# A change to a kernel

A Trainium2 kernel in raw Bass. Each change is traced through the code before it is run; then its result is given, and at the end why.

## The inputs

From the reference program:

~~~python
D_MODEL = 1024
BATCH = 1
SEQ = 512
DEPTH = 2
CHUNK = 64
N_A_LAYERS = DEPTH // 2
N_B_LAYERS = DEPTH - N_A_LAYERS
SSM_EXPAND = 2
D_INNER = SSM_EXPAND * D_MODEL
SSM_HEAD_DIM = 64
SSM_HEADS = D_INNER // SSM_HEAD_DIM
SSM_GROUPS = 8
SSM_HEADS_PER_GROUP = SSM_HEADS // SSM_GROUPS
D_STATE = 128
D_CONV = 4
CONV_DIM = D_INNER + 2 * SSM_GROUPS * D_STATE
D_IN_PROJ = 2 * D_INNER + 2 * SSM_GROUPS * D_STATE + SSM_HEADS
DT_MIN = 1e-3
DT_MAX = 1e-1
SB_HEADS = 16
SB_HEAD_DIM = D_MODEL // SB_HEADS
SB_WIDTH = SB_HEADS * SB_HEAD_DIM
Q_BLOCK = 128
D_FF = 4 * D_MODEL
DEEPNORM_ALPHA = (2 * DEPTH) ** 0.25
DEEPNORM_BETA = (8 * DEPTH) ** -0.25
LN_EPS = 1e-5
RMS_EPS = 1e-5
DEPTH_2 = 1
HEAD_DIM = 64
RWKV_HEADS = 8
RWKV_WIDTH = RWKV_HEADS * HEAD_DIM
ATT_HEADS = 8
ATT_WIDTH = ATT_HEADS * HEAD_DIM
IDX_HEADS = 8
IDX_DIM = 64
DECAY_RANK = 64
AAA_RANK = 64
GATE_RANK = 128
MAX_TOPK = 256
ROPE_THETA = 10000.0
D_FF_2 = ((8 * D_MODEL // 3 + 255) // 256) * 256
def setup_inputs(seed=0):
    out = dict(first_inputs(seed))
    for name, value in second_inputs(seed + 1).items():
        if name != "x":
            out[name + "_2"] = value
    return out
def setup_inputs(seed=0):
    import zlib
    import numpy as np
    out = dict(_drawn_inputs(seed))
    spreads = {}
    factors = {'ssm_conv_b': 2.854, 'k_k_2': 46.237, 'k_a_2': 2.833, 'lnx_g_2': 3.516, 'lnx_b_2': 24.234}
    for name, (base, spread) in spreads.items():
        noise = np.random.default_rng([zlib.crc32(name.encode()), seed]).standard_normal(out[name].shape)
        drawn = base * np.exp(spread * noise) if base else spread * noise
        out[name] = __import__('jax').numpy.asarray(drawn.astype(out[name].dtype))
    for name, factor in factors.items():
        out[name] = (out[name] * factor).astype(out[name].dtype)
    return out
~~~

## The kernel

This version passes the check below. Parts that the changes do not touch are left out, as marked.

~~~python
import itertools
import math
from contextlib import ExitStack
import numpy as np
import concourse.bass as bass
from concourse import mybir
F32 = mybir.dt.float32
F32R = mybir.dt.float32r
ALU = mybir.AluOpType
ACT = mybir.ActivationFunctionType
AX_X = mybir.AxisListType.X
P = 128
SEQ = 512
# ... lines 14 to 30 left out
SSM_GROUPS = 8
# ... lines 32 to 45 left out
NHEAD = 8
# ... lines 47 to 61 left out
class Gemm:
    def __init__(self, kit, w, k_tiles, c0, cols, feature, k_from=0, banks=BANKS):
        self.kit, self.feature, self.banks = kit, feature, banks
        self.chunk0, self.tile0, self.phase0 = len(kit.chunks), kit.tiles, kit.phase_tile0
        self.parts = []
# ... lines 67 to 82 left out
    def tensor(self, pe, x, after=None, norm=None):
        kit = self.kit
# ... lines 85 to 100 left out
    def part(self, pe, x, i, tile, n, blocks):
        kit = self.kit
        tiles = n // P if self.feature else NT
        for b, (k0, nk) in enumerate(blocks):
            pe.wait_ge(kit.chunk_split, i + b + 1)
            w = kit.split_ring[(i + b) % SPLIT]
            for m in range(tiles):
                t = tile + m
                if b == 0 and t - self.phase0 >= self.banks:
                    pe.wait_ge(kit.tile_free, t - self.banks + 1)
                out = kit.psum[:, (t - self.phase0) % self.banks, 0:WIDE if self.feature else n]
                for k in range(nk):
                    xk = x(k0 + k)
                    pairs = ((w.high, xk.high), (w.low, xk.high), (w.high, xk.low))
                    for q, (wp, xp) in enumerate(pairs):
                        first = b == 0 and k == 0 and q == 0
                        last = b == len(blocks) - 1 and k == nk - 1 and q == 2
                        if self.feature:
                            mm = pe.matmul(out, wp[:, k, m * P:(m + 1) * P], xp, start=first, stop=last)
                        else:
                            mm = pe.matmul(out, xp[:, m * P:(m + 1) * P], wp[:, k, 0:n], start=first, stop=last)
                if b == len(blocks) - 1:
                    mm.then_inc(kit.tile_ready, 1)
                elif m == tiles - 1:
                    mm.then_inc(kit.part_used, 1)
                yield
# ... lines 127 to 133 left out
        kit = self.kit
# ... lines 135 to 161 left out
    def halves(self, pe, x, n, blocks, norm):
        kit = self.kit
        half = SEQ // 2
        for s in range(2):
            norm.wait_read(pe, 2 * s + 1)
            cols = slice(s * half, (s + 1) * half)
            for b, (k0, nk) in enumerate(blocks):
# ... lines 169 to 172 left out
                for m in range(n // P):
# ... lines 174 to 177 left out
                    for k in range(nk):
                        xk = x(k0 + k)
                        for q, (wp, xp) in enumerate(((w.high, xk.high), (w.low, xk.high), (w.high, xk.low))):
                            first = b == 0 and k == 0 and q == 0
                            last = b == len(blocks) - 1 and k == nk - 1 and q == 2
# ... lines 183 to 198 left out
class Project:
    def __init__(self, kit, w, k_tiles, k_from=0):
        self.kit = kit
# ... lines 202 to 224 left out
        kit = self.kit
# ... lines 226 to 237 left out
    def tensor(self, pe, x, before=None, norm=None):
        kit = self.kit
# ... lines 240 to 251 left out
        for t in range(NT):
            for n in range(2):
                for b, (k0, nk) in enumerate(self.tail):
# ... lines 255 to 261 left out
                    last = b == len(self.tail) - 1
# ... lines 263 to 276 left out
        self.eng, self.sem, self.n = eng, sem, 0
# ... lines 278 to 287 left out
class Kit:
# ... lines 289 to 291 left out
        self.psum = self.tensor_psum("psum", [P, BANKS, WIDE])
# ... lines 293 to 310 left out
    def tensor_sb(self, name, shape, dtype=F32):
        return self.ctx.enter_context(self.nc.sbuf_tensor(name, shape, dtype))
    def split_chunks(self, pool, upto):
        for i in range(self.split_done, min(upto, len(self.chunks))):
            _, _, nk, _, n = self.chunks[i]
# ... lines 316 to 325 left out
    def tensor_psum(self, name, shape):
        return self.ctx.enter_context(self.nc.psum_tensor(name, shape, F32))
# ... lines 328 to 331 left out
    def sem(self, name):
        return self.ctx.enter_context(self.nc.semaphore(name))
# ... lines 334 to 345 left out
class Norm:
    def __init__(self, kit, m, gemm, alpha, mode, eps, gain=None, final=None):
        self.kit, self.m, self.gemm, self.alpha, self.mode, self.gain = kit, m, gemm, alpha, mode, gain
# ... lines 349 to 404 left out
    def inverse(self, dve, step, t, root):
        m = self.m
        dve.wait_ge(self.s_std, self.root0 + self.roots * t + root + 1)
        r, w, ms = m.rstd[:, t:t + 1], m.std[:, t:t + 1], m.ms[:, t:t + 1]
        step(dve.reciprocal(r, w))
        step(dve.tensor_scalar(w, r, r, ms, ALU.mult, ALU.mult))
        step(dve.tensor_scalar(w, w, -0.5, 1.5, ALU.mult, ALU.add))
        step(dve.tensor_scalar(r, r, w, None, ALU.mult))
        return r
    def vector(self, dve):
        m = self.m
        step = self.kit.vector_chain(dve)
# ... lines 417 to 478 left out
    def rows(self, act, gain, bias=None):
        act.dma_start(self.m.rows[:, 0, :], gain.partition_broadcast(P)).then_inc(self.s_rows, 16)
        if bias is not None:
            act.dma_start(self.m.rows[:, 1, :], bias.partition_broadcast(P)).then_inc(self.s_rows, 16)
def project_norm(nc, kit, m, w, k_tiles, x, alpha, tag, gain=None, mode="ln", eps="ln", late=False):
# ... lines 484 to 497 left out
    kit.norm = norm
    return tensor, vector, scalar, gpsimd
def cut_pair_masks(kit, m, pool):
    cut = Chain(pool, m.pair_masks_cut)
# ... lines 502 to 505 left out
        part = m.pair_mask[:, n, :].rearrange("p (q h r) -> p q h r", h=2, r=b)[:, :, half, :]
        lo = 0 if n == 0 else b
        cut(pool.memset(part, 1.0))
        cut(pool.affine_select(out=part, in_=part, compare_op=ALU.is_ge, fill=0.0, base=-lo,
                               pattern=[[-2 * b, P // (2 * b)], [0, b]], channel_multiplier=1))
        cut(pool.affine_select(out=part, in_=part, compare_op=ALU.is_ge, fill=0.0, base=lo + b - 1,
                               pattern=[[2 * b, P // (2 * b)], [0, b]], channel_multiplier=-1))
def mlp(nc, kit, m, w1, w2, tag, mode="ln", eps="ln", gain=None):
# ... lines 514 to 516 left out
    before = kit.norm
# ... lines 518 to 529 left out
    def scalar(act):
        norm.rows(act, *m.ln_rows[tag])
# ... lines 532 to 544 left out
        step = kit.vector_chain(dve)
# ... lines 546 to 559 left out
    kit.norm = norm
# ... lines 561 to 569 left out
def setup(nc, kit, m, a):
# ... lines 571 to 576 left out
    def gpsimd(pool):
        base = Chain(pool, s_base)
        fills = [(m.ident, 0.0), (m.ones, 1.0), (m.upper, 1.0), (m.upper_strict, 1.0),
# ... lines 580 to 585 left out
        cut = Chain(pool, s_sel)
        cut.mark(pool.affine_select(out=m.ident[:, :], in_=m.ident[:, :], compare_op=ALU.not_equal, fill=1.0, base=0,
# ... lines 588 to 590 left out
    def scalar(act):
        for n in range(2 * NT):
            act.wait_ge(s_tr, n + 1)
            t, j = n // 2, n % 2
            act.activation(m.xin.high[:, 4 * j:4 * j + 4, t * P:(t + 1) * P],
                           kit.psum[:, n % 4, :].rearrange("p (q c) -> p q c", q=4), ACT.Copy).then_inc(s_high, 1)
        act.wait_ge(s_tr, 2 * NT + 1)
        nrow = sum(n for _, n in ROWS)
        act.activation(m.par_cols[:, 0, 0:nrow], kit.psum[:, 4, 0:nrow], ACT.Copy)
        act.activation(m.par_cols[:, 1, :], kit.psum[:, 4, P:2 * P], ACT.Copy)
    def tensor(pe):
        pe.wait_ge(s_sel, 1)
        for n in range(2 * NT):
# ... lines 604 to 608 left out
            for q in range(4):
                mm = pe.transpose(kit.psum[:, n % 4, q * P:(q + 1) * P], m.h[:, t, (4 * j + q) * P:(4 * j + q + 1) * P],
                                  m.ident[:, :])
            mm.then_inc(s_tr, 1)
        pe.wait_ge(s_par, 16 * (len(ROWS) + 4))
        nrow = sum(n for _, n in ROWS)
        pe.transpose(kit.psum[:, 4, 0:nrow], m.par_rows[0:nrow, 0, :], m.ident[0:nrow, 0:nrow])
        pe.transpose(kit.psum[:, 4, P:2 * P], m.par_rows[:, 1, :], m.ident[:, :]).then_inc(s_tr, 1)
# ... lines 617 to 625 left out
def more_constants(kit, m, pool):
    cut = Chain(pool, m.constants_cut)
    for t, sign, b in ((m.upper, 1, 0), (m.upper_strict, 1, -1), (m.neg_lower, -1, 0)):
        cut.mark(pool.affine_select(out=t[:, :], in_=t[:, :], compare_op=ALU.is_ge, fill=0.0, base=b,
                                    pattern=[[sign, P]], channel_multiplier=-sign))
    cut(pool.tensor_scalar(m.ident_r, m.ident, 1.0, 0.0, ALU.mult, ALU.add))
# ... lines 632 to 635 left out
def mamba_in(nc, kit, m, a):
# ... lines 637 to 652 left out
    def tensor(pe):
        def turn(j):
            for n in range(4 * j, 4 * j + 4):
# ... lines 656 to 660 left out
                for c in range(NT):
                    mm = pe.transpose(kit.psum[:, BK + n % 2, c * P:(c + 1) * P], tile(n)[:, c * P:(c + 1) * P],
                                      m.ident[:, :])
                mm.then_inc(s_tr, 1)
        g.tensor(pe, m.x_tile, after=lambda j: turn(j - 1) if j >= 1 else None)
# ... lines 666 to 673 left out
    def vector(dve):
        step = kit.vector_chain(dve)
        for n in range(XBC_TILES):
# ... lines 677 to 682 left out
            for d in (1, 2):
                step(dve.scalar_tensor_tensor(out=acc[:, d:], in0=ps[:, :SEQ - d], scalar=w[3 - d], in1=acc[:, d:],
                                              op0=ALU.mult, op1=ALU.add))
            dve.scalar_tensor_tensor(out=acc[:, 3:], in0=ps[:, :SEQ - 3], scalar=w[0], in1=acc[:, 3:],
# ... lines 687 to 695 left out
        step(dve.scalar_tensor_tensor(out=m.dt[:, :, :], in0=m.dt_raw[:, :, :], scalar=0.0, in1=m.dt_abs[:, :, :],
                                      op0=ALU.max, op1=ALU.add))
# ... lines 698 to 705 left out
    def scalar(act):
        def turned(n):
# ... lines 708 to 710 left out
            act.activation(dst, kit.psum[:, BK + n % 2, :].rearrange("p (c d) -> p c d", c=NT), ACT.Copy).then_inc(s_tf, 1)
# ... lines 712 to 716 left out
        act.activation(m.head_rows[:, 1, :], m.head_rows[:, 1, :], ACT.Exp).then_inc(s_exp, 1)
        act.wait_ge(s_abs, 1)
        act.activation(m.dt_abs[:, :, :], m.dt_abs[:, :, :], ACT.Exp, scale=-1.0).then_inc(s_exp, 1)
        act.wait_ge(s_exp, 2)
        act.activation(m.dt_abs[:, :, :], m.dt_abs[:, :, :], ACT.Ln, bias=m.one).then_inc(s_exp, 1)
        act.wait_ge(s_cs, 1)
        cs, end = kit.psum[:, 6, 0:P], kit.psum[:, 7, 0:P]
        act.activation(m.ncs[:, :, :].rearrange("p a b -> p (a b)"), cs, ACT.Copy, scale=-1.0)
        act.activation(m.ecs[:, :, :].rearrange("p a b -> p (a b)"), cs, ACT.Exp)
        act.activation(m.eend[:, :, :].rearrange("p a b -> p (a b)"), end, ACT.Exp).then_inc(s_cr, 1)
        act.wait_ge(s_sum, 1)
        act.activation(m.wend[:, :, :], m.wend[:, :, :], ACT.Exp).then_inc(s_we, 1)
# ... lines 729 to 733 left out
def mamba_scan(nc, kit, m, a):
# ... lines 735 to 741 left out
    STEPS = NT * SSM_GROUPS
    GW = HPG * 64
# ... lines 744 to 747 left out
    def tensor(pe):
        def first(i):
# ... lines 750 to 782 left out
        for i in range(STEPS + 2):
            if i < STEPS:
                first(i)
            if i >= 2:
                second(i - 2)
    def scalar(act):
        for i in range(STEPS):
# ... lines 790 to 793 left out
            for r in range(HPG):
                h = g * HPG + r
                ins = act.activation(m.decay[:, i % 3, r, :], kit.psum[:, 2 + i % 2, r * P:(r + 1) * P], ACT.Exp,
                                     bias=m.ncs[:, c, h:h + 1])
            ins.then_inc(s_e, 1)
    def gpsimd(pool):
# ... lines 800 to 814 left out
        for i in range(STEPS):
            weigh(i)
            skip(i)
    def vector(dve):
# ... lines 819 to 845 left out
        for i in range(STEPS + 1):
            if i < STEPS:
# ... lines 848 to 851 left out
def mamba_gate(nc, kit, m, a):
# ... lines 853 to 860 left out
    GW = D_INNER // SSM_GROUPS
    def tensor(pe):
        g.tensor(pe, m.x_tile)
        for n in range(X_TILES):
# ... lines 865 to 870 left out
            for c in range(NT):
                mm = pe.transpose(kit.psum[:, n % 4, c * P:(c + 1) * P], m.y[:, c, n * P:(n + 1) * P], m.ident[:, :])
            mm.then_inc(s_tr, 1)
    def scalar(act):
        act.dma_start(m.h, a["x"].rearrange("b (t p) d -> (b p) t d", p=P)).then_inc(m.h_landed, 16)
        for n in range(g.count):
# ... lines 877 to 880 left out
            if n % NT == NT - 1:
                j = n // NT
                act.wait_ge(s_ss, j + 1)
                act.activation(m.gstd[:, :, 2 * j:2 * j + 2], m.gss[:, :, 2 * j:2 * j + 2], ACT.Sqrt, bias=m.eps["rms"],
                               scale=1.0 / GW).then_inc(s_std, 1)
        for n in range(X_TILES):
            act.wait_ge(s_tr, n + 1)
            act.activation(m.y_tile(n).high, kit.psum[:, n % 4, :], ACT.Copy, scale=m.col("norm_w", n))\
               .then_inc(s_yhigh, 1)
    def vector(dve):
        step = kit.vector_chain(dve)
        def norm(j):
            dve.wait_ge(s_std, j + 1)
            r = m.gstd[:, :, 2 * j:2 * j + 2]
            step(dve.reciprocal(r, r))
# ... lines 896 to 898 left out
        for n in range(g.count):
# ... lines 900 to 906 left out
            for q in range(2):
                yq = y[:, q * GW:(q + 1) * GW]
                step(dve.tensor_tensor_reduce(out=m.sq_tmp[:, 0:GW], in0=yq, in1=yq, scale=1.0, scalar=0.0,
# ... lines 910 to 921 left out
def sb_project(nc, kit, m, a):
# ... lines 923 to 925 left out
    before = kit.norm
# ... lines 927 to 930 left out
    def scalar(act):
        for g, dst in ((gq, m.qF), (gk, m.kF)):
            for n in range(g.count):
                ps = g.wait_tile(act, n)
                act.activation(dst[:, n, :], ps, ACT.Copy, scale=HD ** -0.5 if g is gq else 1.0)\
                   .then_inc(kit.tile_free, 1)
        for n in range(gv.count):
            ps = gv.wait_tile(act, n)
            act.activation(m.vTok[:, n % NT, (n // NT) * WIDE:(n // NT + 1) * WIDE], ps, ACT.Copy)\
# ... lines 940 to 943 left out
def sb_attend(nc, kit, m, a):
# ... lines 945 to 958 left out
    SPANS = [(2, 896, 384, (2, 3)), (1, 512, 384, (1,)), (0, 0, 512, (0,))]
    NS = len(SPANS)
    def bank(h, b, q=None):
        n, c = BANK[b]
        c += (0 if q is None else q - b * P)
        return kit.psum[:, 3 * (h % 2) + n, c:BANK[b][1] + SEQ - b * P]
    def packed(buf, h, b, q=None):
        c = START[b] + (0 if q is None else q - b * P)
        return buf[:, h % 2, c:START[b] + SEQ - b * P]
    def own_queries(buf, h, n):
        _, c, w, blocks = SPANS[n]
# ... lines 970 to 972 left out
    def later(h, b, q=None):
        c = {1: 0, 0: 2 * P}[b]
        return m.later[:, h % 2, c + (0 if q is None else q - (b + 1) * P):c + SEQ - (b + 1) * P]
    def rows(h):
        return slice((h % 2) * 64, (h % 2) * 64 + 64)
    def tensor(pe):
        def logits(h):
            for n, (_, _, _, blocks) in enumerate(SPANS):
                if h >= 2:
                    pe.wait_ge(s_w, NS * (h - 2) + n + 1)
                for b in blocks:
                    mm = pe.matmul(bank(h, b), m.kF[rows(h), h // 2, b * P:(b + 1) * P], m.qF[rows(h), h // 2, b * P:],
                                   start=(b != 3), stop=True, skip_group_check=True)
                mm.then_inc(s_z, 1)
        def exponents(h):
            for n, (_, _, _, blocks) in enumerate(SPANS):
                pe.wait_ge(s_lo, NS * h + n + 1)
                for b in blocks:
# ... lines 991 to 995 left out
                    elif b < 2:
# ... lines 997 to 1000 left out
        def out(h):
            if h >= 2:
                pe.wait_ge(s_of, h - 1)
            o = kit.psum[rows(h), 6 + h % 2, :]
# ... lines 1005 to 1017 left out
    def scalar(act):
        act.preload_act_table_set("natural_log_exp_and_others")
        def ln(h):
            for n, (bk, c, w, _) in enumerate(SPANS):
# ... lines 1022 to 1028 left out
            act.activation(t, t, ACT.Exp, scale=-1.0).then_inc(s_exp, 1)
            act.wait_ge(s_exp, h + 1)
            act.activation(t, t, ACT.Ln, bias=m.one).then_inc(s_ln, 1)
        ln(0)
        for h in range(SB_HEADS + 1):
            if h + 1 < SB_HEADS:
                ln(h + 1)
            if h < SB_HEADS:
                if h >= 2:
                    act.wait_ge(s_o, h - 1)
                for n, (bk, c, w, _) in enumerate(SPANS):
                    act.wait_ge(s_x, NS * h + n + 1)
                    act.activation(m.wt[:, h % 2, c:c + w], kit.psum[:, 3 * (h % 2) + bk, 0:w], ACT.Exp)\
                       .then_inc(s_w, 1)
            if h >= 1:
                act.wait_ge(s_o, h)
                act.activation(m.xin.high[rows(h - 1), (h - 1) // 2, :], kit.psum[rows(h - 1), 6 + (h - 1) % 2, :], ACT.Copy)\
                   .then_inc(s_oh, 1)
    def vector(dve):
        step = kit.vector_chain(dve)
        def softplus(h):
            dve.wait_ge(s_ln, h + 1)
            for n, (bk, c, w, _) in enumerate(SPANS):
# ... lines 1052 to 1061 left out
        def low(h):
            dve.wait_ge(s_oh, h + 1)
            dve.tensor_tensor(m.xin.low[rows(h), h // 2, :], kit.psum[rows(h), 6 + h % 2, :],
                              m.xin.high[rows(h), h // 2, :].bitcast(F32), ALU.subtract).then_inc(s_of, 1)
# ... lines 1066 to 1098 left out
        mm = pe.matmul(kit.psum[:, bank, n:n + 2], m.sqF[:, t, c * P:(c + 1) * P],
                       m.halves.rearrange("p (g d) -> p g d", g=2)[:, :, 0], start=True, stop=True)
    return mm
def spread_heads(kit, m, pe, bank, t):
    for c in range(NT):
        n = 2 * (NT * t + c)
        for g in range(2):
            mm = pe.matmul(kit.psum[g * 64:g * 64 + 64, bank, c * P:(c + 1) * P],
                           m.by_head[:, n + g:n + g + 1].broadcast_to([P, 64]), m.ident[:, :], start=True, stop=True)
    return mm
def second_front(nc, kit, m, a):
# ... lines 1110 to 1112 left out
    gl = Gemm(kit, w_in, KD, 12 * P, 2 * P, True, banks=NT)
    gk = Gemm(kit, w_in, KD, 4 * P, RW, True, banks=NT)
    gr = Gemm(kit, w_in, KD, 0, RW, True, banks=NT)
    gv = Gemm(kit, w_in, KD, 8 * P, RW, True, banks=NT)
    before = kit.norm
    WIDE_ROWS = [12, 13, 4, 5, 6, 7, 0, 1, 2, 3, 8, 9, 10, 11]
# ... lines 1119 to 1124 stand in the diff
    s_rot = kit.sem("index_rotated")
    s_tr = kit.sem("index_transposed")
    s_tf = kit.sem("index_transpose_read")
    s_ix = kit.sem("index_products_ready")
    s_relu = kit.sem("index_relu_ready")
    s_acc = kit.sem("index_terms_added")
    s_fut = kit.sem("future_filled")
    s_rq = kit.sem("queries_keys_rotated")
    s_qt = kit.sem("queries_keys_transposed")
    s_qf = kit.sem("queries_keys_read")
    s_sh = kit.sem("shift_own_part_ready")
    s_lg = kit.sem("logits_ready")
# ... lines 1137 to 1142 stand in the diff
    s_o = kit.sem("sparse_out_ready")
    s_yc = kit.sem("sparse_out_copied")
    s_up = kit.sem("lora_weights_landed")
    s_lin = kit.sem("lora_inputs_ready")
    s_lo = kit.sem("lora_products_ready")
# ... lines 1148 to 1157 left out
    def block(t):
        return slice(t * P, (t + 1) * P)
# ... lines 1160 to 1164 left out
    def bias(t):
        at = t * (t + 1) // 2 * P
        return m.bias_r[:, at:at + (t + 1) * P]
    def pair(p):
        t, hp = p // NHP, p % NHP
        return t, hp, (t + 1) * P
    def landed(p):
        if p < 0 or p >= PAIRS or p % 8 < 6:
            return []
        n = 2 + 4 * (p // 8) + 2 * (p % 8 - 6)
        return [n, n + 1]
    def tensor(pe):
        qkv = ga.stream(pe, m.x_tile)
        wide = itertools.chain(*(g.stream(pe, m.x_tile) for g in (gl, gk, gr, gv)))
        def go_on(stream, n):
            for _ in range(n):
                next(stream)
        def turn_index(t):
            pe.wait_ge(s_rot, t + 1)
            for j in range(2):
# ... lines 1185 to 1188 left out
                if j == 0:
                    for q in range(4):
                        mm = pe.transpose(kit.psum[:, bank, q * P:(q + 1) * P], m.idxTok[:, t, q * P:(q + 1) * P],
                                          m.ident[:, :])
                else:
                    for s in range(2):
                        mm = pe.matmul(kit.psum[half(s), bank, s * P:(s + 1) * P], m.idxTok[:, t, ATT:ATT + HD],
                                       m.ident[:, :], start=True, stop=True)
                mm.then_inc(s_tr, 1)
        def index_pair(p):
            t, hp, n = pair(p)
# ... lines 1200 to 1203 left out
            for s in range(2):
                pe.matmul(kit.psum[:, 4 + (2 * p + s) % 4, 0:n], m.idxF[half(s), hp, block(t)], m.kidx[half(s), 0:n],
                          start=True, stop=True).then_inc(s_ix, 1)
        def turn_qk(t):
            if t == 0:
                pe.wait_ge(s_relu, STEPS)
            pe.wait_ge(s_rq, t + 1)
            for j in range(2):
# ... lines 1212 to 1214 left out
                for q in range(4):
                    k = 4 * j + q
                    mm = pe.transpose(kit.psum[:, 4 + n % 4, q * P:(q + 1) * P], m.qkTok[:, t, k * P:(k + 1) * P],
                                      m.ident[:, :])
                mm.then_inc(s_qt, 1)
        def logits(p):
            t, hp, n = pair(p)
# ... lines 1222 to 1225 left out
            for s in range(2):
                pe.matmul(kit.psum[:, 4 + s, 0:n], m.attq[half(s), hp, block(t)], m.attk[half(s), hp, 0:n],
# ... lines 1228 to 1230 left out
            for s in range(2):
                pe.matmul(kit.psum[:, 4 + s, 0:n], m.ident_r[:, :], bias(t), start=False, stop=True).then_inc(s_lg, 1)
        def turn(i):
            t = pair(i // 2)[0]
            pe.wait_ge(s_sc, i + 1)
# ... lines 1236 to 1242 stand in the diff
            pe.wait_ge(s_tc, 2 * p + 2)
            if p >= 1:
                pe.wait_ge(s_yc, p)
            for b in range(t + 1):
                for s in range(2):
                    mm = pe.matmul(kit.psum[half(s), 7, 0:P], m.vT[:, b, (2 * hp + s) * 64:(2 * hp + s + 1) * 64],
                                   m.probT[:, s, block(b)], start=(b == 0), stop=(b == t), skip_group_check=True)
# ... lines 1250 to 1256 left out
        for p in range(PAIRS):
# ... lines 1258 to 1263 left out
        for p in range(PAIRS + 2):
            if p < PAIRS:
# ... lines 1266 to 1269 left out
            if 1 <= p <= PAIRS:
                turn(2 * p - 2)
            go_on(wide, 1)
            if 1 <= p <= PAIRS:
# ... lines 1274 to 1276 left out
        pe.wait_ge(s_yc, PAIRS)
        for t in range(NHP):
            if t >= 2:
                pe.wait_ge(s_act, 2 * t - 2)
            for s in range(2):
                pe.matmul(kit.psum[:, 4 + (2 * t + s) % 4, :], m.up_w[half(s), block(t)], m.rwF[half(s), 12, :],
# ... lines 1283 to 1293 left out
    def scalar(act):
        act.dma_start(m.rope[:, :, :], a["rope"].rearrange("(t p) c -> p t c", p=P)).then_inc(s_cs, 16)
        def take(g, n):
            j, t, w = n // NT, n % NT, g.parts[n // NT][0]
# ... lines 1298 to 1300 left out
            act.activation(dst, ps[:, 0:w], ACT.Copy).then_inc(kit.tile_free, 1)
        def copy_index(t):
            act.wait_ge(s_tr, 2 * t + 1)
            ps = kit.psum[:, 4 + (2 * t) % 4, :]
            act.activation(m.idxF[:, :, block(t)], ps.rearrange("p (q c) -> p q c", q=4), ACT.Copy).then_inc(s_tf, 1)
            act.wait_ge(s_tr, 2 * t + 2)
            ps = kit.psum[:, 4 + (2 * t + 1) % 4, :]
            act.activation(m.kidx[0:64, block(t)], ps[0:64, 0:P], ACT.Copy)
            act.activation(m.kidx[64:P, block(t)], ps[64:P, P:2 * P], ACT.Copy).then_inc(s_tf, 1)
        def relu(i):
            n = pair(i // 2)[2]
# ... lines 1312 to 1315 left out
        def copy_qk(t):
            for j in range(2):
# ... lines 1318 to 1320 left out
                if j == 0:
                    act.activation(m.attq[:, :, block(t)], ps, ACT.Copy, scale=HD ** -0.5).then_inc(s_qf, 1)
                else:
                    act.activation(m.attk[:, :, block(t)], ps, ACT.Copy).then_inc(s_qf, 1)
        def own_part(n):
            f = WIDE_ROWS[n]
            act.wait_ge(kit.tile_ready, gl.tile0 + n + 1)
            ps = kit.psum[:, (gl.tile0 - gl.phase0 + n) % NT, :]
            act.activation(m.rwF[:, f, :], ps, ACT.Copy, scale=m.rest_mu[:, f:f + 1]).then_inc(s_sh, 1)
# ... lines 1330 to 1338 stand in the diff
            act.wait_ge(s_pt, i + 1)
            if i >= 2:
                act.wait_ge(s_o, i // 2)
# ... lines 1342 to 1347 stand in the diff
            act.activation(m.ybF[:, hp, block(t)], kit.psum[:, 7, 0:P], ACT.Copy).then_inc(s_yc, 1)
        for n in range(gi.count):
            take(gi, n)
        copy_index(0)
        copy_index(1)
        for t in range(2, NT):
# ... lines 1354 to 1356 left out
        for p in range(PAIRS):
# ... lines 1358 to 1364 left out
            take(ga, n)
        act.wait_ge(s_mu, 1)
        for t in range(NT):
            copy_qk(t)
        own_part(0)
        own_part(1)
# ... lines 1371 to 1380 stand in the diff
                sparse_out(p - 2)
            for n in landed(p):
                own_part(n)
        act.wait_ge(kit.tile_free, gl.tile0 + 2)
        act.activation(m.rwF[0:64, 12, :], m.rwF[0:64, 12, :], ACT.Tanh).then_inc(s_lin, 1)
        act.activation(m.rwF[:, 13, :], m.rwF[:, 13, :], ACT.Sigmoid).then_inc(s_lin, 1)
        for t in range(NHP):
            act.wait_ge(s_lo, 2 * t + 1)
            act.activation(m.sg[:, t, :], kit.psum[:, 4 + (2 * t) % 4, :], ACT.Sigmoid, bias=m.col("w0", t)).then_inc(s_act, 1)
            act.wait_ge(s_lo, 2 * t + 2)
            act.activation(m.aF[:, t, :], kit.psum[:, 4 + (2 * t + 1) % 4, :], ACT.Sigmoid, bias=m.col("a0", t))\
# ... lines 1392 to 1396 left out
        for t in range(NHP):
# ... lines 1398 to 1402 left out
            for c in range(NT):
                mid, nmid = m.mid[:, 0, t, c:c + 1], m.mid[:, 1, t, c:c + 1]
                act.activation(e[:, 0, block(c)], m.prev_cs[:, t % 2, block(c)], ACT.Exp, bias=mid, scale=-DECAY_UNIT)
                act.activation(e[:, 1, block(c)], m.cs[:, t % 2, block(c)], ACT.Exp, bias=mid, scale=-DECAY_UNIT)
                act.activation(e[:, 2, block(c)], m.cs[:, t % 2, block(c)], ACT.Exp, bias=nmid, scale=DECAY_UNIT)
            act.activation(m.emid[:, :, t], m.mid[:, 1, t, :], ACT.Exp).then_inc(s_ex, 1)
    def gpsimd(pool):
        for t in range(NT):
            kit.split_chunks(pool, ga.chunk0 + 10 + t)
            pool.wait_ge(s_acc, (t + 1) * NHEAD)
            last = score(t)[:, t * P:]
            pool.affine_select(out=last, in_=last, compare_op=ALU.is_ge, fill=FUTURE,
# ... lines 1415 to 1421 left out
    def vector(dve):
        step = kit.vector_chain(dve)
# ... lines 1424 to 1434 left out
        def add_term(i):
            t, hp, n = pair(i // 2)
            h = i % NHEAD
            dve.wait_ge(s_relu, i + 1)
            r, w, sc = m.relu[:, i % 2, 0:n], m.widx[:, t, h:h + 1], score(t)
            if h == 0:
                dve.tensor_scalar(sc, r, w, 0.0, ALU.mult, ALU.add).then_inc(s_acc, 1)
# ... lines 1442 to 1460 stand in the diff
            dve.tensor_scalar(bias(t), sc, -FAR, FAR, ALU.mult, ALU.add).then_inc(s_bias, 1)
        def shift(n):
            f = WIDE_ROWS[n]
            dve.wait_ge(s_sh, n + 1)
            p, ps = m.rwF[:, f, :], kit.psum[:, (gl.tile0 - gl.phase0 + n) % NT, :]
            dve.scalar_tensor_tensor(out=p[:, 1:], in0=ps[:, :SEQ - 1], scalar=m.col("mu", f), in1=p[:, 1:],
                                     op0=ALU.mult, op1=ALU.add).then_inc(kit.tile_free, 1)
        def peak(i):
            n = pair(i // 2)[2]
# ... lines 1470 to 1483 stand in the diff
        for t in range(NT):
            gi.wait_free(dve, NT + t)
            step(rotate(t, m.idxTok[:, t, 0:ATT + HD], NHEAD + 1))
            dve.tensor_copy(m.widx[:, t, :], m.idxTok[:, t, ATT + HD:IDXW]).then_inc(s_rot, 1)
        for i in range(STEPS):
            add_term(i)
# ... lines 1490 to 1514 stand in the diff
            step(dve.tensor_scalar(kk, k, m.col("k_k", t), None, ALU.mult))
            dve.tensor_tensor(m.sqF[:, t, :], kk, kk, ALU.mult).then_inc(s_kk, 1)
        for t in range(NHP):
            k, ae = m.rwF[:, 4 + t, :], m.tmpF[:, 0, :]
            dve.wait_ge(s_act, 2 * t + 2)
            step(dve.tensor_scalar(ae, m.aF[:, t, :], -1.0, m.col("k_a", t), ALU.add, ALU.mult))
            step(dve.scalar_tensor_tensor(out=k, in0=ae, scalar=1.0, in1=k, op0=ALU.add, op1=ALU.mult))
            if t == 0:
                dve.wait_ge(s_kr, 1)
                step(dve.tensor_scalar(m.by_head[:, :], m.by_head[:, :], 1e-12, None, ALU.max))
                dve.reciprocal(m.by_head[:, :], m.by_head[:, :]).then_inc(s_ki, 1)
# ... lines 1526 to 1528 left out
        def scan(t):
# ... lines 1530 to 1532 left out
            for c in range(NT):
                step.mark(dve.tensor_tensor_scan(cs[:, block(c)], m.ones[:, :], sg[:, block(c)], 0.0, ALU.mult, ALU.add))
# ... lines 1535 to 1539 left out
        def scale(t):
# ... lines 1541 to 1544 left out
        for t in range(NHP + 1):
            if t < NHP:
                scan(t)
            if t == 0:
                for n in range(10, 14):
                    shift(n)
            if t >= 1:
                scale(t - 1)
    return tensor, vector, scalar, gpsimd
def rwkv_scan(nc, kit, m, a):
# ... lines 1555 to 1578 left out
    def rows(g):
# ... lines 1580 to 1588 left out
    def block(c):
        return slice(c * P, (c + 1) * P)
    def head(h):
        return slice(h * 64, (h + 1) * 64)
    kap = lambda g, q, blk: m.kkF[rows(g), q, blk]
    rho = lambda g, q, blk: m.rwF[rows(g), q, blk]
    bet = lambda g, q, blk: m.aF[rows(g), q, blk]
    gam = lambda g, q, blk: m.rwF[rows(g), 4 + q, blk]
    PAIRS = [(kap, bet), (bet, kap), (gam, kap), (bet, rho), (gam, rho)]
    GQ = [(g, q) for g in range(2) for q in range(NHP)]
    def tensor(pe):
        def turn(c):
# ... lines 1601 to 1603 left out
            for n, src in enumerate((m.kkF, m.aF, m.rwF, m.rwF)):
                off = (0, 0, 4, 8)[n]
                for q in range(NHP):
                    mm = pe.transpose(kit.psum[:, n, q * P:(q + 1) * P], src[:, off + q, block(c)], m.ident[:, :])
                mm.then_inc(s_tt, 1)
        def pairs(c, k0, k1):
            for k in range(k0, k1):
                (left, right), g = PAIRS[k // 2], k % 2
# ... lines 1612 to 1614 left out
                elif k < RINGP:
# ... lines 1616 to 1618 left out
                for q in range(NHP):
                    mm = pe.matmul(kit.psum[:, pair_bank(k), q * P:(q + 1) * P], left(g, q, block(c)),
                                   right(g, q, block(c)), start=True, stop=True)
                mm.then_inc(s_pr, 1)
        def level(c, lv):
# ... lines 1624 to 1626 left out
            def turn_x(lv, g):
                pe.wait_ge(s_xu, level_step(c, lv, g) + 1)
                for q in range(NHP):
                    mm = pe.transpose(quad(4 + g)[:, q], m.X[d][:, g, q, :], m.ident[:, :])
# ... lines 1631 to 1650 left out
        def mixes(c):
# ... lines 1652 to 1659 left out
            for g, q in GQ:
                mm = pe.matmul(quad(7)[rows(g), q], m.kapC[d][:, head(2 * q + g)], m.X[d][:, g, q, :],
                               start=True, stop=True)
            mm.then_inc(s_w, 1)
        def state_reads(c):
# ... lines 1665 to 1668 left out
            for g, q in GQ:
                z = kit.psum[:, 6 + g, q * 64:(q + 1) * 64]
                mm = pe.matmul(z, m.X[d][:, g, q, :], m.D[:, head(2 * q + g)], start=True, stop=(c == 0))
                if c > 0:
                    mm = pe.matmul(z, m.WT[rows(g), q, :], m.S[d][rows(g), q, :], start=False, stop=True)
            mm.then_inc(s_z, 1)
        def new_state(c):
# ... lines 1676 to 1679 left out
            for g, q in GQ:
                n, hd = kit.psum[rows(g), 6, q * 64:(q + 1) * 64], head(2 * q + g)
# ... lines 1682 to 1684 left out
        def outputs(c):
            d = c % 2
            for g, q in GQ:
                if g == 1 and q == 0 and c < NT - 1:
                    pe.wait_ge(s_nr, c + 1)
                y, hd = quad(7 - g)[rows(g), q], head(2 * q + g)
                pe.matmul(y, m.SA[:, hd], m.br[d][:, g, q, :], start=True, stop=False)
                mm = pe.matmul(y, m.vC[d][:, hd], m.gr[d][:, g, q, :], start=False, stop=(c == 0))
                if c > 0:
                    mm = pe.matmul(y, m.S[d][rows(g), q, :], rho(g, q, block(c)), start=False, stop=True)
# ... lines 1695 to 1709 left out
        for part in (mixes, state_reads, new_state, outputs):
            part(NT - 1)
    def scalar(act):
        def copies(c):
# ... lines 1714 to 1716 left out
            for n, dst in enumerate((m.kapC, m.betC, m.gamC, m.vC)):
                act.wait_ge(s_tt, 4 * c + n + 1)
                act.activation(dst[d][:, :], kit.psum[:, n, :], ACT.Copy).then_inc(s_tr, 1)
        def mixes(c):
            act.wait_ge(s_d, c + 1)
            act.activation(m.D[:, :], kit.psum[:, 6, :], ACT.Copy).then_inc(s_dc, 1)
            act.wait_ge(s_w, c + 1)
            act.activation(m.WT, quad(7), ACT.Copy).then_inc(s_dc, 1)
        def corrections(c):
            act.wait_ge(s_z, c + 1)
            sa = m.SA[:, :].rearrange("p (q g d) -> p q g d", g=2, d=64)
            for g in range(2):
                ins = act.activation(sa[:, :, g, :], kit.psum[:, 6 + g, 0:NHP * 64].rearrange("p (q d) -> p q d", d=64),
                                     ACT.Copy, scale=-1.0)
            ins.then_inc(s_sa, 1)
        def outputs(c):
            act.wait_ge(s_y, c + 1)
            for g in range(2):
                act.activation(m.yaF[rows(g), :, block(c)], quad(7 - g)[rows(g)], ACT.Copy).then_inc(s_yc, 1)
        for c in range(NT):
# ... lines 1737 to 1740 left out
            for lv in range(1, LEVELS):
                for g in range(2):
                    act.wait_ge(s_u, level_step(c, lv, g) + 1)
                    act.activation(m.U[:, g], quad(g), ACT.Copy).then_inc(s_uc, 1)
                if lv == 2 and c >= 1:
                    outputs(c - 1)
        for part in (mixes, corrections, outputs):
# ... lines 1748 to 1758 left out
    def vector(dve):
        step = kit.vector_chain(dve)
        def masks(c):
# ... lines 1762 to 1766 left out
            for k in range(PAIR_STEPS):
# ... lines 1768 to 1770 left out
                if n == 0:
                    step(dve.tensor_copy(m.kb[:, g], ps))
                    step(dve.tensor_tensor(m.Y[:, g], m.kb[:, g], across(m.pair_mask[:, 1, :], NHP), ALU.mult))
                    dve.tensor_tensor(m.Y[:, g], across(m.ident[:, :], NHP), m.Y[:, g], ALU.subtract).then_inc(s_pm, 1)
                elif n == 1:
                    x = m.X[d][:, g]
                    step(dve.tensor_tensor(x, ps, across(m.pair_mask[:, 0, :], NHP), ALU.mult))
                    dve.tensor_tensor(x, across(m.ident[:, :], NHP), x, ALU.subtract).then_inc(s_pm, 1)
# ... lines 1779 to 1808 left out
def rwkv_finish(nc, kit, m, a):
# ... lines 1810 to 1817 left out
    s_inv = kit.sem("head_inverse_ready")
# ... lines 1819 to 1826 left out
    def tensor(pe):
# ... lines 1828 to 1840 left out
        pe.wait_ge(s_inv, 1)
        for t in range(NHP):
            spread_heads(kit, m, pe, t, t).then_inc(s_spread, 1)
    def scalar(act):
# ... lines 1845 to 1849 left out
        act.activation(m.by_head[:, :], kit.psum[:, 0, 0:m.by_head.shape[1]], ACT.Sqrt, bias=m.eps["lnx"], scale=1.0 / HD)\
           .then_inc(s_rt, 1)
        for t in range(NHP):
# ... lines 1853 to 1855 left out
            act.activation(m.yaR.high[:, t, :], m.yaF[:, t, :], ACT.Copy).then_inc(s_high, 1)
        for t in range(NHP):
            act.activation(m.ybR.high[:, t, :], m.ybF[:, t, :], ACT.Copy).then_inc(s_yb, 1)
    def vector(dve):
        step = kit.vector_chain(dve)
# ... lines 1861 to 1872 left out
        dve.reciprocal(m.by_head[:, :], m.by_head[:, :]).then_inc(s_inv, 1)
# ... lines 1874 to 1889 left out
def merge(nc, kit, m, a):
# ... lines 1891 to 1907 left out
    def scalar(act):
        for j, (ga, gb, ya, yb) in enumerate(plan):
# ... lines 1910 to 1916 left out
            for n in range(4):
                act.wait_ge(s_sum, 4 * j + n + 1)
                act.activation(m.mergedR.high[:, 4 * j + n, :], m.gate_a[:, n, :], ACT.Copy).then_inc(s_high, 1)
# ... lines 1920 to 1936 left out
def ffn(nc, kit, m, a, final):
# ... lines 1938 to 1947 left out
    before = kit.norm
    norm = Norm(kit, m, down[1], 1.0, "last", "norm", final=final)
# ... lines 1950 to 1960 left out
    def scalar(act):
        norm.rows(act, m.normf)
        n = 0
        for q, sub in enumerate(plan):
            for gg, gu in sub:
# ... lines 1966 to 1971 left out
                for i in range(gu.count):
# ... lines 1973 to 1975 left out
                    act.activation(m.hid.high[:, n + i - HALF[q], :], m.gate_a[:, (n + i) % 4, :], ACT.Copy)\
# ... lines 1977 to 2004 left out
class Memory:
    def __init__(self, kit):
        self.h = self.own(kit, "residual", NT, D)
        xin = kit.tensor_sb("x_split", [P, 2, KD, SEQ], F32R)
        self.xin = Split(xin[:, 0], xin[:, 1])
        consts = kit.tensor_sb("constants", [P, 7, P])
        self.ident, self.ones, self.upper, self.upper_strict, self.halves, self.neg_ones, self.neg_lower = \
# ... lines 2012 to 2026 left out
        self.nmax, self.psum_row = (kit.tensor_sb(n, [P, 4, 1]) for n in ("neg_max", "prob_sum"))
        self.prec = kit.tensor_sb("prob_inverse", [P, 2, 1])
# ... lines 2029 to 2031 left out
        self.rows = self.part(self.rows_mem, 0, 2, D)
# ... lines 2033 to 2035 left out
        hid = kit.nc.alloc_sbuf_tensor_at("hidden_split", [P, 2, HID, SEQ], F32R, offset=big_at)
# ... lines 2037 to 2049 left out
        self.bcF = self.part(b, 0, 2 * SSM_GROUPS, SEQ)
        self.past_r = self.hid.low[:, 8, 0:P]
        self.xring = self.part(b, 8192, 8, SEQ)
# ... lines 2053 to 2061 left out
        self.relu_tmp, self.sq_tmp2 = self.part(b, 16384, 2, SEQ), self.part(b, 17408, 2, SEQ)
        self.unit = self.part(b, 16384, NT, D)
        self.qF, self.kF = self.part(b, 0, KD, SEQ), self.part(b, 4096, KD, SEQ)
# ... lines 2065 to 2067 left out
        self.rwF = self.part(b, 0, RW_COLS // P, SEQ)
        self.qkTok = self.part(b, 3072, NT, 2 * ATT)
        self.vT = self.part(b, 11264, NT, ATT)
        self.idxTok = self.part(b, 13312, NT, IDXW)
        self.attq = self.part(b, 15648, NHP, SEQ)
        self.attk = self.part(b, 17696, NHP, SEQ)
        self.rope_tmp = self.part(b, 2048, 2, SEQ)
        self.kidx = self.part(s, 0, SEQ)
        self.idxF = self.part(r, 0, 4, SEQ)
# ... lines 2077 to 2083 stand in the diff
        self.sqF = self.part(b, 15360, NHP, SEQ)
        self.tmpF = self.part(b, 17408, 1, SEQ)
        self.eF = [self.part(b, 17920, 3, SEQ), self.part(r, 512, 3, SEQ)]
        self.cs, self.prev_cs = self.part(s, 0, 2, SEQ), self.part(b, 19456, 2, SEQ)
        self.up_w = self.part(r, 0, RW)
        places = [self.part(b, 11264, 2, NHP, P), self.part(b, 12288, 2, NHP, P)] + \
# ... lines 2090 to 2092 left out
        self.X, self.gk, self.br, self.gr = (
            [first, self.part(w, 1024 * n, 2, NHP, P)]
            for n, first in enumerate((X0, gk0, br0, self.part(s, 0, 2, NHP, P))))
# ... lines 2096 to 2099 left out
        self.bonus = self.part(b, 17408, NHP, SEQ)
# ... lines 2101 to 2104 left out
        self.gate_a, self.gate_b = self.part(b, 16384, 4, SEQ), self.part(b, 18432, 4, SEQ)
# ... lines 2106 to 2117 left out
    def part(self, mem, at, *dims):
        ap = mem[:, at:at + int(np.prod(dims))]
        names = "abcd"[:len(dims)]
        if len(dims) == 1:
            return ap
        return ap.rearrange(f"p ({' '.join(names)}) -> p {' '.join(names)}", **dict(zip(names, dims)))
    def col(self, name, k):
        return self.par_cols[:, 0, self.col0[name] + k:self.col0[name] + k + 1]
def build(nc, a, out):
    with ExitStack() as ctx:
        kit = Kit(nc, ctx)
# ... lines 2129 to 2137 left out
        plan = [
# ... lines 2139 to 2155 left out
            ("last", lambda: ffn(nc, kit, m, a, out)),
# ... lines 2157 to 2166 left out
        block = ctx.enter_context(nc.Block())
# ... lines 2168 to 2176 left out
        @block.sync
        def _(sp):
# ... lines 2179 to 2188 left out
            rows = out.rearrange("(t p) d -> p t d", p=P)
            for t in range(NT):
                sp.wait_ge(m.last_norm.s_norm, m.last_norm.tok0 + t + 1)
                sp.dma_start(rows[:, t, :], m.h[:, t, :]).then_inc(out_written, 16)
            sp.wait_ge(out_written, 16 * NT)
        @block.tensor
        def _(pe):
            run(pe, 0)
        @block.vector
        def _(dve):
            run(dve, 1)
        @block.scalar
        def _(act):
            run(act, 2)
        @block.gpsimd
        def _(pool):
# ... lines 2205 to 2215 left out
def kernel(**inputs):
# ... lines 2217 to 2233 left out
    out = nc.dram_tensor("out_dram", (1, SEQ, D), F32, kind="ExternalOutput").ap()
# ... lines 2235 to 2237 left out
~~~

## The check

Each version is built for the chip and then run in the instruction-level simulator with its race detector on. The run must end, and the outputs must be finite and agree with the reference within bounds. A version can fail by a data race, a semaphore race, a deadlock, NaN or inf, wrong values, a read of memory that it has not written, or a refusal by the build. The simulator fills memory that was never written with NaN and refuses most reads of bytes that still belong to an earlier tile.

## Change 1, to the kernel above

~~~diff
--- before.py
+++ after.py
@@ -1119,6 +1119,7 @@
     STEPS = NT * NHEAD
     PAIRS = STEPS // 2
     ROUNDS = TOPK // 8
+    CHOICE = [2, 2, 2, 2, 3, 3, 2, 3, 3, 3, 3, 4]
     IDX_SCALE = HD ** -0.5 * NHEAD ** -0.5
     s_mu = kit.sem("shift_weights_ready")
     s_cs = kit.sem("rope_table_landed")
@@ -1137,6 +1138,7 @@
     s_bias = kit.sem("key_bias_ready")
     s_max = kit.sem("logit_max_ready")
     s_p = kit.sem("exponentials_ready")
+    s_inv = kit.sem("row_inverse_ready")
     s_sc = kit.sem("probabilities_ready")
     s_pt = kit.sem("probabilities_transposed")
     s_tc = kit.sem("probabilities_copied")
@@ -1236,7 +1238,7 @@
             if i >= 1:
                 pe.wait_ge(s_tc, i)
             for b in range(t + 1):
-                mm = pe.transpose(kit.psum[:, 6, block(b)], m.prob[:, i % 2, block(b)], m.ident[:, :])
+                mm = pe.transpose(kit.psum[:, 6, block(b)], m.prob[:, i % 4, block(b)], m.ident[:, :])
             mm.then_inc(s_pt, 1)
         def out(p):
             t, hp, n = pair(p)
@@ -1330,9 +1332,9 @@
         def exp(i):
             n = pair(i // 2)[2]
             act.wait_ge(s_max, i + 1)
-            if i >= 2:
-                act.wait_ge(s_pt, i - 1)
-            act.activation(m.prob[:, i % 2, 0:n], kit.psum[:, 4 + i % 2, 0:n], ACT.Exp, bias=m.nmax[:, i % 4, :],
+            if i >= 4:
+                act.wait_ge(s_pt, i - 3)
+            act.activation(m.prob[:, i % 4, 0:n], kit.psum[:, 4 + i % 2, 0:n], ACT.Exp, bias=m.nmax[:, i % 4, :],
                            accum_out=m.psum_row[:, i % 4, :]).then_inc(s_p, 1)
         def copy(i):
             n = pair(i // 2)[2]
@@ -1342,6 +1344,12 @@
             else:
                 act.wait_ge(s_acc, STEPS)
             act.activation(m.probT[:, i % 2, 0:n], kit.psum[:, 6, 0:n], ACT.Copy).then_inc(s_tc, 1)
+        def normalise(p):
+            n = pair(p)[2]
+            act.wait_ge(s_inv, p + 1)
+            for s in range(2):
+                x = m.prob[:, (2 * p + s) % 4, 0:n]
+                act.activation(x, x, ACT.Copy, scale=m.prec[:, s, :]).then_inc(s_sc, 1)
         def sparse_out(p):
             t, hp, n = pair(p)
             act.wait_ge(s_o, p + 1)
@@ -1371,10 +1379,11 @@
         for p in range(PAIRS + 2):
             if p < PAIRS:
                 exp(2 * p)
+                exp(2 * p + 1)
             if 1 <= p <= PAIRS:
                 copy(2 * p - 2)
             if p < PAIRS:
-                exp(2 * p + 1)
+                normalise(p)
             if 1 <= p <= PAIRS:
                 copy(2 * p - 1)
             if p >= 2:
@@ -1442,19 +1451,19 @@
             else:
                 dve.wait_ge(s_acc, i)
                 dve.scalar_tensor_tensor(out=sc, in0=r, scalar=w, in1=sc, op0=ALU.mult, op1=ALU.add).then_inc(s_acc, 1)
-        def choose(t, part=0, parts=1):
+        def choose(t, rounds=ROUNDS, first=True, last=True):
             sc, wk = score(t), m.work[:, 0:(t + 1) * P]
-            if part == 0:
+            if first:
                 dve.wait_ge(s_fut, t + 1)
             if t == 0:
                 step(dve.tensor_scalar(sc, sc, FUTURE / 2, None, ALU.is_ge))
             else:
-                if part == 0:
+                if first:
                     step(dve.tensor_scalar(wk, sc, IDX_SCALE, None, ALU.mult))
-                for _ in range(ROUNDS // parts):
+                for _ in range(rounds):
                     step(dve.max(m.best[:, :], wk))
                     step(dve.match_replace(wk, m.best[:, :], wk, REMOVED))
-                if part < parts - 1:
+                if not last:
                     return
                 step(dve.tensor_scalar(wk, wk, REMOVED, None, ALU.is_equal))
                 step(dve.scalar_tensor_tensor(out=sc, in0=sc, scalar=FUTURE / 2, in1=wk, op0=ALU.is_ge, op1=ALU.mult))
@@ -1470,14 +1479,10 @@
             dve.wait_ge(s_lg, i + 1)
             dve.tensor_reduce(m.nmax[:, i % 4, :], kit.psum[:, 4 + i % 2, 0:n], AX_X, ALU.max, negate=True)\
                .then_inc(s_max, 1)
-        def normalise(p):
-            n = pair(p)[2]
+        def inverse(p):
             dve.wait_ge(s_p, 2 * p + 2)
             rows = slice((2 * p) % 4, (2 * p) % 4 + 2)
-            step(dve.reciprocal(m.prec[:, :, 0], m.psum_row[:, rows, 0]))
-            for s in range(2):
-                x = m.prob[:, s, 0:n]
-                dve.tensor_scalar(x, x, m.prec[:, s, :], None, ALU.mult).then_inc(s_sc, 1)
+            dve.reciprocal(m.prec[:, :, 0], m.psum_row[:, rows, 0]).then_inc(s_inv, 1)
         mu0 = m.col0["mu"]
         dve.tensor_scalar(m.rest_mu, m.par_cols[:, 0, mu0:mu0 + RW_COLS // P], -1.0, 1.0, ALU.mult, ALU.add).then_inc(s_mu, 1)
         dve.wait_ge(s_cs, 16)
@@ -1490,25 +1495,26 @@
             if i == NHEAD:
                 choose(0)
             elif i >= 2 * NHEAD:
-                choose(1, i - 2 * NHEAD, 2 * NHEAD)
+                choose(1, 1, i == 2 * NHEAD, i == STEPS - 1)
         for t in range(NT):
             ga.wait_free(dve, NT + t)
             if t >= 1:
                 dve.wait_ge(s_rq, t)
             rotate(t, m.qkTok[:, t, :], 2 * NHEAD).then_inc(s_rq, 1)
-        choose(2)
         shift(0)
         shift(1)
         for p in range(PAIRS + 2):
-            if 1 <= p <= PAIRS:
-                normalise(p - 1)
-            for n in landed(p - 1):
-                shift(n)
-            if p < NHEAD:
-                choose(3, p, NHEAD)
             if p < PAIRS:
                 peak(2 * p)
                 peak(2 * p + 1)
+            if p < 7:
+                choose(2, CHOICE[p], p == 0, p == 6)
+            elif p < 12:
+                choose(3, CHOICE[p], p == 7, p == 11)
+            for n in landed(p - 1):
+                shift(n)
+            if p < PAIRS:
+                inverse(p)
         dve.wait_ge(s_o, PAIRS)
         for t in range(NHP):
             k, kk = m.rwF[:, 4 + t, :], m.kkF[:, t, :]
@@ -2077,7 +2083,7 @@
         self.rope = self.part(s, 512, NT, HD)
         self.relu, self.score, self.work = self.part(b, 7168, 2, SEQ), self.part(b, 8192, 1280), self.part(b, 9472, SEQ)
         self.bias_r = self.hid.low[:, 0:3, :].rearrange("p a b -> p (a b)")
-        self.prob, self.probT = self.part(b, 9984, 2, SEQ), self.part(b, 7168, 2, SEQ)
+        self.prob, self.probT = self.part(b, 4096, 4, SEQ), self.part(b, 7168, 2, SEQ)
         self.ybF = self.part(b, 13312, NHP, SEQ)
         self.kkF, self.aF, self.sg = (self.part(b, 7168 + 2048 * n, NHP, SEQ) for n in range(3))
         self.yaF = self.kkF
~~~

### Trace

**Step 1. The hunks.**
- `CHOICE`, twelve round counts.
- A semaphore `s_inv`, local to `second_front`.
- `turn` reads `m.prob[:, i % 4]` instead of `i % 2`.
- `exp` writes slot `i % 4` and waits `s_pt >= i - 3` from `i = 4`.
- `normalise` moves to the scalar queue: it waits `s_inv`, scales in place by `m.prec` and increments `s_sc`.
- Scalar loop: exp, exp, copy, normalise, copy.
- `choose` takes `rounds, first, last`.
- `inverse` on the vector queue writes `m.prec` and increments `s_inv`.
- `choose(1)` runs one round per call; `choose(2)` is spread over p = 0..6 and `choose(3)` over p = 7..11. Peaks come first, inverse last.
- `m.prob` moves from words 9984..11008 of `b` to 4096..6144.

**Step 2. Who else owns words 4096..6144?** `rwF` starts at 0 with 512 words a row, so these are rows 8..11. `qkTok` is 3072..7168 and covers them too. The scalar queue runs `copy_qk(t)` for all four t before the first `exp`. Those copies consume transposes of `qkTok`, and the matmul queue finishes in order, so the last copy follows the last read of `qkTok`. The exact waits are in left-out lines 1318 to 1320, but the copied PSUM data can only come from those transposes.

Rows 8..11 are positions 10..13 of `WIDE_ROWS`. `landed(6)` gives 2, 3, `landed(7)` 4, 5, `landed(14)` 6, 7 and `landed(15)` 8, 9. Within the pair loop `own_part` therefore touches rows 4..7 and 0..3, words 0..4096. Rows 12 and 13 sit at 6144..7168. Positions 10..13 come after the loop on the scalar queue, behind `copy(31)`, which waits `s_pt >= 32`. The vector side shifts them later still. The new place is free while `prob` lives.

**Step 3. Does `bias_r` cross it?** It is `hid.low[:, 0:3]`; the base and `HID` are left out. `bias(t)` starts at `t * (t + 1) // 2 * P`, a total of 1280 words, the size of `score`. If it lay in 3072..7168, biases 0 and 1, made before `qkTok` is consumed, would meet `qkTok` already. `past_r` at low row 8, just where `xring` ends (12288), suggests low begins at 8192, on top of `score`. No overlap with 4096..6144 follows from the printed lines.

**Step 4. Four slots of `prob`.** `exp(4)` writes slot 0 and waits `s_pt >= 1`: `turn(0)` has read it. `exp(17)` writes slot 1 after `s_pt >= 14`, so `turn(13)` is done. `exp(31)` waits 28, so `turn(27)`, slot 3, is done. `normalise(p)` uses `(2p + s) % 4`: for p = 1 slots 2, 3, for p = 15 slots 2, 3 (30, 31). `turn(30)` reads slot 2. The indices agree.

**Step 5. Same-engine read after write on the scalar queue.** `normalise(p)` reads what `exp(2p)` and `exp(2p+1)` wrote. It waits `s_inv >= p + 1`; `inverse(p)` issues only after `s_p >= 2p + 2`. The chain through the vector engine carries both completions. `turn(i)` waits `s_sc >= i + 1`, and `s_sc` now has one incrementer, twice a pair, in index order.

**Step 6. Is `m.prec`, with only one pair of slots, overwritten early?** `inverse(1)` writes it while `normalise(0)` may read it. `inverse(1)` needs `s_p >= 4`, incremented on completion of `exp(3)`, queued behind `normalise(0)`. The Trainium skill's PSUM page calls the ScalarE queue strict FIFO, so `normalise(0)` is over. For p = 15, `s_p >= 32` stands behind `normalise(14)` likewise.

`psum_row` slots 0, 1 are rewritten by `exp(4)`, after `normalise(0)` has waited for `inverse(0)`. `nmax` slot 0 is rewritten by `peak(4)`, after `inverse(1)` saw `s_p >= 4`, past `exp(0)`.

**Step 7. Can the new order deadlock?** Scalar trip p: `exp(2p+1)` needs `s_max >= 2p + 2`, from peaks now at the head of vector trip p, and `s_pt >= 2p - 2`, from matmul trip p - 1. `turn(2p-3)` there needs `s_sc >= 2p - 2` from `normalise(p-2)` and `s_tc >= 2p - 3` from `copy(2p-4)`; both are in earlier scalar trips. The peaks need logits(p), whose place in lines 1266 to 1269 is left out, but that block stands before the turns of the trip.

`copy(2p-2)` needs `turn(2p-2)`, which needs `normalise(p-1)`, one trip back. `normalise(p)` needs `inverse(p)`, behind only peaks, `choose` and shifts of `landed(p-1)`. Those shifts need `own_part` from scalar trip p - 1. At p = 7 positions 2, 3 come from scalar trip 6; at p = 16 positions 8, 9 come from trip 15. The cycle is open.

The wide stream needs `tile_free` from shifts, now behind the peaks. Tile 6 needs `shift(2)`, vector trip 7; tile 10 needs `shift(6)`, trip 15, before the stream's tail. The exact pace is left out, yet `landed` fits two new tiles in trip 8 at the earliest, and the logits of the trip stand ahead of its visible `go_on`.

**Step 8. Rounds and bias timing.** `ROUNDS` is `TOPK // 8`, and `TOPK` is left out. `choose(0)` keeps all 128 past keys and `choose(1)` still selects among 256, so 128 is the consistent value: 16 rounds. `choose(1)` runs for i = 16..31, sixteen calls of 1. `CHOICE[0:7]` sums to 2+2+2+2+3+3+2 = 16; the last five to 3+3+3+3+4 = 16. The first and last flags fall at 0 and 6, then 7 and 11.

Logits with t = 2 start at pair 8, bias ready at p = 6; with t = 3 at pair 12, ready at p = 11, after peaks 22 and 23 only. `work` is used by one t at a time, each access to it behind `step`, and `best` likewise.

**Step 9. Operands and banks.** Copy with a `[P, 1]` scale pointer is legal by the ScalarE page of the Trainium skill, and in and out are SBUF fp32. `reciprocal` takes `[P, 2]` to `[P, 2]`. Bank 4 or 5 is read by `exp` only after its own peak; `peak(2p+1)` and `exp(2p)` use different banks. Whether one more semaphore fits cannot be totalled; growth is one.

**Step 10. Weighing.** No fault was found. The riskiest new access is the rewrite of the single `m.prec` against the scalar reads, closed by `dve.wait_ge(s_p, 2 * p + 2)` behind the FIFO queue; next is `prob` over rows 8..11, closed by `landed`. What remains is the left-out order on the matmul queue. The forecast is a pass.

Verdict before the run: it passes the check (chance of passing: 87 in 100).

### Result

The version passed the check. It also gave the right result on a Trainium2 chip.

## Why change 1 passed

A near version deadlocked:

~~~text
DeadlockException: Deadlock detected!
simulate(): machine quiescent with 22 timeline(s) still parked — deadlock:
  core 0 I-16061: parked on SemWait { wait: SyncWait { sync_type: semaphore, id: 182, ant_name: Some("shift_own_part_ready"), wait_mode: sem_ge_imm, wait_value: Some(3), wait_reg: None }, receive_overhead_ns: 7 }
  core 0 I-18718: parked on SemWait { wait: SyncWait { sync_type: semaphore, id: 187, ant_name: Some("row_inverse_ready"), wait_mode: sem_ge_imm, wait_value: Some(7), wait_reg: None }, receive_overhead_ns: 8 }
[cut]
~~~

From that version to this one:

~~~diff
--- before.py
+++ after.py
@@ -1512,5 +1512,5 @@
             elif p < 12:
                 choose(3, CHOICE[p], p == 7, p == 11)
-            for n in landed(p):
+            for n in landed(p - 1):
                 shift(n)
             if p < PAIRS:
~~~

The change puts `normalise(p)` on the scalar queue, where it waits `s_inv >= p + 1`. It stands there ahead of `own_part(n)` for `landed(p)`. On the vector queue `inverse(p)` stands behind the shifts, and `shift(n)` waits `s_sh >= n + 1`. The rule, taken from the code and the strict FIFO queues in the Trainium skill's PSUM page: a shift ahead of `inverse(p)` may only need an `own_part` that stands ahead of `normalise(p)`. `for n in landed(p - 1):` keeps that. In vector trip 7 the shifts of positions 2 and 3 need `own_part` from scalar trip 6, and of the inverses that trip needs none later than `inverse(6)`, already issued.

The near version had `for n in landed(p):`. Trip 6 is the first with landed tiles, since `landed(6)` is [2, 3]. `shift(2)` waited for `shift_own_part_ready` to reach 3. `own_part(2)` stood behind `normalise(6)`, which waited for `row_inverse_ready` to reach 7, and `inverse(6)` stood behind `shift(2)`. Both waits and both values are in the message; the cut part names other parked timelines.

The trace in hindsight. Step 7 decided it: "At p = 7 positions 2, 3 come from scalar trip 6" is the relation that the near version broke. One side remark is false and one is loosely worded. Step 6 says psum_row "slots 0, 1 are rewritten by `exp(4)`"; `exp(4)` writes slot 0 and `exp(5)` slot 1, both behind `normalise(0)`, so the conclusion stands. Step 7 says "`landed` fits two new tiles in trip 8 at the earliest"; that can hold only for the trip in which the stream starts tiles, which the printed lines do not settle. As for finished tiles, `landed(8)` is empty, and after `landed(7)` the next come with `landed(14)`. The place of `bias_r` in step 3, `TOPK` as 128 in step 8, and in step 7 the logits' place and the wide stream's pace, rested on left-out lines. The pass shows no fault from them in the simulator, and the chip run gave the right result; neither proves the assumed values.

To carry over. When work moves to another in-order queue and gains a semaphore back to the first, write out what stands ahead of each wait and each increment on both queues, at the first trip where an occasional item such as `landed` is not empty.
